# A change to a kernel

A Trainium2 kernel in raw Bass. Each change is traced through the code before it is run; then its result is given, and at the end why.

## The inputs

From the reference program:

~~~python
D_MODEL = 1024
BATCH = 1
SEQ = 256
DEPTH = 2
DEC_BATCH = 8
DEC_SEQ = 4
PAST_LEN = 2048
PAGE_SIZE = 128
D_MIX = 2 * D_MODEL
D_POOL = D_MIX // 4
POOL_WINDOWS = (2, 4, 8, 16)
POOL_GROUPS = len(POOL_WINDOWS)
POOL_GROUP = D_POOL // POOL_GROUPS
POOL_BUF = max(POOL_WINDOWS) - 1
D_SSM = D_MIX - D_POOL
HEAD_DIM = 64
N_HEADS = D_SSM // HEAD_DIM
N_GROUPS = 4
HEADS_PER_GROUP = N_HEADS // N_GROUPS
D_STATE = 128
CONV_W = 4
CHUNK = 128
D_XBC = D_SSM + 2 * N_GROUPS * D_STATE
D_IN_PROJ = D_POOL + D_SSM + D_XBC + N_HEADS
D_FF = 2816
N_EXPERTS = 8
TOP_K = 2
D_FF_EXPERT = 2816
N_DENSE = (DEPTH + 1) // 2
N_MOE = DEPTH // 2
ALPHA = (2.0 * DEPTH) ** 0.25
BETA = (8.0 * DEPTH) ** -0.25
LN_EPS = 1e-5
RMS_EPS = 1e-6
kernel_name = "pool_ssd_hybrid_decode_step"
~~~

The reference program's inputs, by name, type and shape:

~~~text
x_prompt: float32 [1, 256, 1024]
x_sample: float32 [8, 4, 1024]
state_pool: float32 [2, 8, 15, 512]
state_conv: float32 [2, 8, 3, 2560]
state_ssm: float32 [2, 8, 24, 64, 128]
w_in: float32 [2, 1024, 4632]
conv_w: float32 [2, 4, 2560]
conv_b: float32 [2, 2560]
dt_bias: float32 [2, 24]
A_log: float32 [2, 24]
D_skip: float32 [2, 24]
ssm_norm_w: float32 [2, 1536]
pool_w: float32 [2, 4, 128, 128]
pool_scale: float32 [2, 512]
w_out: float32 [2, 2048, 1024]
ln1_g: float32 [2, 1024]
ln1_b: float32 [2, 1024]
ln2_g: float32 [2, 1024]
ln2_b: float32 [2, 1024]
ffn_w_gate: float32 [1, 1024, 2816]
ffn_w_up: float32 [1, 1024, 2816]
ffn_w_down: float32 [1, 2816, 1024]
router_w: float32 [1, 1024, 8]
router_b: float32 [1, 8]
moe_w_gate: float32 [1, 8, 1024, 2816]
moe_w_up: float32 [1, 8, 1024, 2816]
moe_w_down: float32 [1, 8, 2816, 1024]
~~~

## The kernel

This version passes the check below. Parts that the changes do not touch are left out, as marked.

~~~python
from contextlib import ExitStack
import numpy as np
import concourse.bass as bass
from concourse import mybir
F32 = mybir.dt.float32
F32R = mybir.dt.float32r
I32 = mybir.dt.int32
ALU = mybir.AluOpType
ACT = mybir.ActivationFunctionType
AX = mybir.AxisListType
P = 128
D = 1024
SEQ = 256
NB, DL = 8, 4
NS = NB * DL
T = SEQ + NS
KD = D // P
# ... lines 18 to 25 left out
NE = 8
# ... lines 27 to 80 left out
C_INVC = C_REV + NE
# ... lines 82 to 84 left out
def shape_constants():
# ... lines 86 to 89 left out
    same = (i[:, None] // DL == i[None, :] // DL) & (i[:, None] < NS) & (i[None, :] < NS)
# ... lines 91 to 95 left out
    c[:, C_REV:C_REV + NE] = NE - np.arange(NE)[None, :]
# ... lines 97 to 100 left out
    c[:NS, C_VAL + 2] = 1.0
# ... lines 102 to 115 left out
        self.sem, self.n, self.it, self.per = sem, 0, 0, 0
# ... lines 117 to 136 left out
        self.engine, self.own, self.last = engine, Count(sem), None
    def did(self, ins, event=None):
        c = event or self.own
        ins.then_inc(c.sem, 1)
        c.n += 1
        self.last = c
        return ins
    def sync(self):
        self.engine.wait_ge(self.last.sem, self.last.value())
def trunk(nc, x_prompt, x_sample, state_pool, state_conv, state_ssm, w_in, conv_w, conv_b, dt_bias, A_log, D_skip,
# ... lines 147 to 149 left out
    with ExitStack() as ctx:
# ... lines 151 to 158 left out
        def sem(name):
            if name not in sems:
                sems[name] = ctx.enter_context(nc.semaphore(name))
            return sems[name]
# ... lines 163 to 189 left out
        rw = m.take("rw", [P, KD, NE])
        rb = m.take("rb", [P, NE])
# ... lines 192 to 219 left out
        ecp = m.take("ecp", [P, ST, P + NS])
# ... lines 221 to 232 left out
        yst = [m3.take(f"yst{i}", [NS, GT * P]) for i in range(2)]
# ... lines 234 to 245 left out
        calone = m.take("calone", [P, NB * (NS + DL)])
# ... lines 247 to 264 left out
        xtokh = m.take("xtokh", [P, 3, D], F32R)
        xtokl = m.take("xtokl", [P, 3, D], F32R)
        acc = m.take("acc", [P, 3, D])
# ... lines 268 to 270 left out
        back = m.take("back", [P, 3 * P], F32R)
# ... lines 272 to 277 left out
        gbc = m.take("gbc", [P, D])
        bbc = m.take("bbc", [P, D])
        gslot = m.take("gslot", [P, 8])
        rt = {n: m.take("rt_" + n, [P, 3, NE]) for n in ("lg", "c1", "oh1", "lg2", "c2", "oh2", "G", "M", "t")}
        posm = m.take("posm", [P, 3, NE + 1])
        r3 = {n: m.take("r3_" + n, [P, 8]) for n in ("v1", "r1", "v2", "r2", "d", "e", "g1", "g2", "st0", "st1", "mv", "rs")}
        cnti = m.take("cnti", [P, 8], I32)
        stat = m.take("stat", [P, 12])
        bank = [ctx.enter_context(nc.psum_tensor(f"bank{i}", [P, 512], F32)) for i in range(8)]
# ... lines 287 to 305 left out
        def split_lo(dve, u):
            dve.wait_ge(hi_done, u.n + 1)
            nc.vector.tensor_tensor(lo[u.slot][:, :], raw[u.slot][:, :], hi[u.slot][:, :].bitcast(F32),
                                    ALU.subtract).then_inc(split_done, 1)
# ... lines 310 to 317 left out
        def zero(out, n, m_=P):
            nc.tensor.matmul(out, zer[:, 0:m_], zer[:, 0:1].to_broadcast([P, n]), start=True, stop=False, skip_group_check=True)
        def add(out, a, b, stop=False):
# ... lines 321 to 335 left out
        def _(sp):
# ... lines 337 to 344 left out
            first(xin[0:NS, 2, :], x_sample.rearrange("b t d -> (b t) d"))
# ... lines 346 to 358 left out
            first(rb[:, :], router_b[0:1, :].to_broadcast([P, NE]))
# ... lines 360 to 400 left out
            def expert(j, u, e):
                kind, c, h = EXPERT[j]
                f0, w = FCH[c]
                if isinstance(e, int):
                    e = slice(e, e + 1)
# ... lines 406 to 415 left out
            with sp.Fori(0, NE) as e:
                for j in range(U_EXP):
                    expert(j, Unit(U_MOE + j, e, U_EXP), e)
            for j in range(AHEAD):
                expert(j, Unit(U_MOE + NE * U_EXP + j), 0)
            sp.wait_ge(sem("count_ready"), 1)
            over = sp.value_load(cnti[0:1, 0:1], min_val=0, max_val=T)
            with sp.If(over > P):
                for r in range(2):
                    b = U_MOE + NE * U_EXP * (1 + r)
                    with sp.Fori(0, NE - 1) as e:
                        for j in range(AHEAD, U_EXP + AHEAD):
                            expert(j % U_EXP, Unit(b + j, e, U_EXP), e + j // U_EXP)
                    for j in range(AHEAD, U_EXP + AHEAD):
                        expert(j % U_EXP, Unit(b + (NE - 1) * U_EXP + j), (NE - 1 + j // U_EXP) % NE)
            for a in range(3):
                sp.wait_ge(sem("out_ready"), a + 1)
                if a < 2:
                    sp.dma_start(y_prompt[0, P * a:P * a + P, :], acc[:, a, :]).then_inc(sem("y_stored"), 16)
                else:
                    sp.dma_start(y_sample.rearrange("b t d -> (b t) d"), acc[0:NS, 2, :])\
# ... lines 437 to 441 left out
        def _(pool):
# ... lines 443 to 451 left out
            for l in range(DEPTH):
# ... lines 453 to 465 left out
                if l:
                    pool.wait_ge(sem("x_ready"), 16 + KD)
# ... lines 468 to 490 left out
                for b in range(3):
                    n = P if b < 2 else NS
                    q = 3 * l + b
                    pool.wait_ge(sem("cb_ready"), q + 1)
                    for g in range(N_GRP):
                        k = 4 * q + g
                        if g == 2:
# ... lines 498 to 501 left out
                            if b == 2:
                                for r in (NS, 2 * NS):
# ... lines 504 to 514 left out
                def blocked(g):
# ... lines 516 to 521 left out
                    ev.did(nc.gpsimd.tensor_tensor(
                        bblk[0:NS, :, :], btok[0:NS, g:g + 1, :].to_broadcast([NS, NB, P]),
                        cst[0:NS, C_BM:C_BM + NB].unsqueeze(2).to_broadcast([NS, NB, P]), ALU.mult), blkm)
# ... lines 525 to 531 left out
                def summed(g):
                    pool.wait_ge(sem("sq_done"), 5 * l + g + 1)
                    for t in (1, 2):
                        if t == 2:
                            ev.sync()
                        ev.did(nc.gpsimd.tensor_tensor(sq[:, GT * g, 0:SEQ], sq[:, GT * g, 0:SEQ],
                                                       sq[:, GT * g + t, 0:SEQ], ALU.add), sqm if t == 2 else None)
# ... lines 539 to 547 left out
            pool.wait_ge(sem("x_ready"), 32)
            pool.dma_start(gbc[:, :], ln2_g[1:2, :].to_broadcast([P, D])).then_inc(sem("ln_bc"), 16)
            pool.dma_start(bbc[:, :], ln2_b[1:2, :].to_broadcast([P, D])).then_inc(sem("ln_bc"), 16)
        @block.scalar
        def _(act):
# ... lines 553 to 555 left out
            def did(ins, name=None):
                if name is None:
                    return ev.did(ins)
                if name not in C:
                    C[name] = Count(sem(name))
                return ev.did(ins, C[name])
# ... lines 562 to 567 left out
            for k in range(KD):
                act.wait_ge(sem("xt_turned"), k + 1)
                did(A.copy(xT[:, k, :], bank[k][:, 0:T]))
                did(A.copy(xh[:, k, :], bank[k][:, 0:T]), "x_done")
            for l in range(DEPTH):
# ... lines 573 to 575 left out
                for h in range(2):
                    w = slice(HD * h, HD * h + HD)
                    did(A.copy(dsk[l][w, :], dskb[l][w, h:NH:2]))
            did(A.activation(expA[:, :], alog[0][:, :], ACT.Exp), "params_ready")
            for l in range(DEPTH):
# ... lines 581 to 657 left out
                for bl in range(3):
                    n = P if bl < 2 else NS
# ... lines 660 to 664 left out
                    for g in range(N_GRP + 1):
# ... lines 666 to 668 left out
                        if g:
# ... lines 670 to 672 left out
                            if bl == 0:
                                act.wait_ge(sem("ecp_mm"), 4 * l + g)
                                did(A.activation(ecp[:, GT * (g - 1):GT * g, :],
                                                 bank[7][:, 0:GT * (P + NS)].rearrange("p (t c) -> p t c", t=GT),
# ... lines 677 to 686 left out
                def by_token(g):
# ... lines 688 to 690 left out
                    did(A.copy(yst[g % 2][:, :], bank[6][0:NS, 0:GT * P]), "yst_ready")
# ... lines 692 to 730 left out
                def norm(v):
# ... lines 732 to 737 left out
                    for d in range(KD):
                        act.wait_ge(sem("ln_scaled"), KD * v + d + 1)
                        bias = par_b[l][:, off + d:off + d + 1]
                        did(A.activation(xT[:, d, :], res[:, d, :], ACT.Identity, bias=bias))
                        did(A.activation(xh[:, d, :], res[:, d, :], ACT.Identity, bias=bias), "x_done")
                norm(2 * l)
                b += U_WOUT
                if l == 0:
                    def silus(up, s):
                        act.wait_ge(used, up.n + RING)
                        did(A.activation(sg[s][:, 0, :], bank[4 * s][:, 0:T], ACT.Silu))
                        did(A.activation(sg[s][:, 1, :], bank[4 * s + 1][:, 0:T], ACT.Silu), "silu_done")
                    def upper(s, f, nth):
                        act.wait_ge(sem("hf_done"), nth + 2)
                        did(A.copy(hh[:, f, :], hf[s][:, :, :]), "hh_done")
                    with act.Fori(0, 3) as i:
                        with ev.own.loop(i, 3, 3), C.setdefault("silu_done", Count(sem("silu_done"))).loop(i, 3, 3), \
                                C.setdefault("hh_done", Count(sem("hh_done"))).loop(i, 3, 3):
                            for j in range(3):
                                split_hi(act, Unit(b + 2 * j + AHEAD, i, 6))
                                silus(Unit(b + 2 * j + 1, i, 6), FFN_SET[j])
                                split_hi(act, Unit(b + 2 * j + 1 + AHEAD, i, 6))
                                upper(FFN_SET[j], bass.ds(6 * i + 2 * j, 2), 3 * i + j)
                    for j in range(9, 11):
                        split_hi(act, Unit(b + 2 * j + AHEAD))
                        silus(Unit(b + 2 * j + 1), FFN_SET[j])
                        split_hi(act, Unit(b + 2 * j + 1 + AHEAD))
                        upper(FFN_SET[j], slice(2 * j, 2 * j + 2), j)
                    b += U_GU
                    with act.Fori(0, 3) as i:
                        for j in range(3):
                            split_hi(act, Unit(b + j + AHEAD, i, 3))
# ... lines 770 to 779 stand in the diff
            act.wait_ge(sem("rt_diff"), 1)
            did(A.activation(r3["e"][:, 0:3], r3["d"][:, 0:3], ACT.Exp), "rt_exp")
            def gathered(it):
                for h in range(2):
                    act.wait_ge(sem("xg_mm"), 2 * it + h + 1)
                    did(A.copy(xgh[:, 4 * h:4 * h + 4, :], bank[2 * h][:, :].rearrange("p (k s) -> p k s", k=4)),
                        "xgh_done")
            def outputs(last):
                act.wait_ge(used, last)
                for h in range(2):
                    did(A.activation(yh[:, 512 * h:512 * h + 512], bank[5 + h][:, :], ACT.Copy,
                                     scale=gslot[:, 0:1]), "yh_done")
            def item(it, b, e, per):
                def unit(j):
                    return Unit(b + j, e, per)
                def turned(c):
                    n = FCH[c][1] // P
                    act.wait_ge(sem("hT_mm"), 6 * it + c + 1)
                    did(A.copy(hTh[c % 2][:, 0:n, :], bank[4][:, 0:P * n].rearrange("p (f s) -> p f s", s=P)),
                        "hTh_done")
                for j in range(U_EXP):
# ... lines 801 to 810 left out
                    if j == J_BACK:
                        act.wait_ge(sem("back_mm"), it + 1)
                        did(A.copy(back[:, 0:T], bank[7][:, 0:T]), "back_done")
                        did(A.copy(gslot[:, 0:1], bank[7][:, T:T + 1]), "back_done")
# ... lines 815 to 818 left out
            def items(base):
                names = dict(xgh_done=2, back_done=2, hTh_done=6, gate_done=6, yh_done=2)
                with act.Fori(0, NE) as e:
                    with ExitStack() as loops:
                        for name, per in names.items():
                            loops.enter_context(C.setdefault(name, Count(sem(name))).loop(e, per, NE))
                        item(e + base, U_MOE + base * U_EXP, e, U_EXP)
                outputs(Unit(U_MOE + (base + NE) * U_EXP - 1).multiplied)
# ... lines 827 to 830 left out
            with act.If(over > P):
                for r in range(2):
                    items(NE * (r + 1))
            for a in range(3):
                n = P if a < 2 else NS
                act.wait_ge(sem("fin_var"), a + 1)
                did(A.activation(r3["rs"][0:n, a:a + 1], r3["rs"][0:n, a:a + 1], ACT.Sqrt), "fin_sqrt")
        @block.vector
        def _(dve):
# ... lines 840 to 842 left out
            def did(ins, name=None):
                if name is None:
                    return ev.did(ins)
                if name not in C:
                    C[name] = Count(sem(name))
                return ev.did(ins, C[name])
# ... lines 849 to 858 left out
            for k in range(KD):
                dve.wait_ge(sem("x_done"), k + 1)
                did(V.tensor_tensor(xl[:, k, :], xT[:, k, :], xh[:, k, :].bitcast(F32), ALU.subtract), "x_ready")
            for j in range(AHEAD):
                split_lo(dve, Unit(j))
            for l in range(DEPTH):
# ... lines 865 to 869 left out
                def conv_tile(c, cc, nth):
                    dve.wait_ge(sem("tile_out"), tile_out(l, nth + 1))
                    for k in range(1, CW):
                        if k > 1:
                            ev.sync()
                        did(V.scalar_tensor_tensor(conv[:, c, 0:COUT], xpad[:, c, k:k + COUT],
                                                   pa[:, cc(R_CW + XT * k)], conv[:, c, 0:COUT], ALU.mult, ALU.add),
# ... lines 877 to 885 left out
                for c in range(18, 20):
                    conv_tile(slice(c, c + 1), lambda r, c=c: slice(c + r, c + r + 1), c)
# ... lines 888 to 891 left out
                did(V.tensor_tensor(D3["v"], bank[7][:, 0:72].rearrange("p (b h) -> p b h", b=3),
                                    bias_h[l][:, :].unsqueeze(1).to_broadcast([P, 3, NH]), ALU.add))
# ... lines 894 to 898 left out
                did(V.tensor_scalar(D3["s2"], D3["e"], 2.0, None, ALU.add))
# ... lines 900 to 907 left out
                for k in (15, 13, 11, 9, 7, 5, 3):
                    ev.sync()
                    did(V.scalar_tensor_tensor(D3["p"], D3["p"], 1.0 / k, D3["s2"], ALU.add, ALU.mult))
                ev.sync()
                did(V.scalar_tensor_tensor(D3["p"], D3["p"], 1.0, D3["s"], ALU.add, ALU.mult))
                did(V.tensor_scalar(D3["a"], D3["v"], 0.0, None, ALU.max))
                ev.sync()
                did(V.scalar_tensor_tensor(D3["dt"], D3["p"], 2.0, D3["a"], ALU.mult, ALU.add))
# ... lines 916 to 919 left out
                def pooling(g, w):
# ... lines 921 to 929 left out
                    did(V.tensor_tensor(pdiff[:, g, 0:SEQ], pdiff[:, g, 0:SEQ], upad[:, g, PB:PB + SEQ],
                                        ALU.subtract))
                    did(V.tensor_tensor(by_sample(pdiff[:, g, SEQ:T]), by_sample(pdiff[:, g, SEQ:T]),
                                        upad[:, g, PS0:].rearrange("p (b k) -> p b k", k=PSEG)[:, :, PB:],
                                        ALU.subtract), "pdiff_done")
                for j in range(6):
                    split_lo(dve, Unit(b + 12 + j + AHEAD))
                    if j == 0:
                        dve.wait_ge(sem("tile_out"), tile_out(l, XT + N_GRP))
                        src, L = upad, PLINE
                        for step, w in enumerate(WINDOWS):
# ... lines 941 to 943 left out
                            did(V.tensor_tensor(out[:, step:N_GRP, lo_:L], src[:, step:N_GRP, lo_:L],
                                                src[:, step:N_GRP, lo_ - half:L - half], ALU.add))
                            ev.sync()
                            src = out
                    for g in ((0,), (1,), (2, 3), (), (), ())[j]:
                        pooling(g, WINDOWS[g])
                    if j == 3:
                        dve.wait_ge(sem("cum_mm"), l + 1)
                        did(V.tensor_copy(D3["cum"], bank[7][:, 128:200].rearrange("p (b h) -> p b h", b=3)))
                        did(V.tensor_copy(D3["tot"], bank[7][:, 256:328].rearrange("p (b h) -> p b h", b=3)))
                        ev.sync()
                        did(V.tensor_tensor(D3["ew"], D3["tot"], D3["cum"], ALU.subtract), "ew_arg")
                        dve.wait_ge(sem("cumh"), l + 1)
                        did(V.tensor_tensor(cumTl[0:NH, :], cumT[0:NH, :], cumTh[0:NH, :].bitcast(F32), ALU.subtract),
                            "cuml")
                for bl in range(3):
                    n = P if bl < 2 else NS
                    q = 3 * l + bl
                    def exponents(g):
                        k = 4 * q + g
                        dve.wait_ge(sem("bc_mm"), k + 1)
                        if g >= 2 or bl:
                            dve.wait_ge(sem("ydiag_mm"), k - 1)
                        for x in range(HG):
                            h = HG * g + x
# ... lines 969 to 975 stand in the diff
                            dve.wait_ge(sem("ydiag_mm"), 4 * q)
                        dve.wait_ge(sem("x_turned"), 3 * q + j + 1)
                        did(V.tensor_tensor(xdt[0:n, 512 * j:512 * j + 512].rearrange("p (h d) -> p h d", d=HD),
# ... lines 979 to 984 stand in the diff
                    did(V.tensor_tensor(cbT[0:n, :, 0:n], bank[4][0:n, 0:4 * n].rearrange("p (g c) -> p g c", g=4),
                                        (tri if bl < 2 else tri2)[0:n, 0:n].unsqueeze(1).to_broadcast([n, 4, n]),
                                        ALU.mult), "cb_ready")
                    for g in range(1, N_GRP):
                        exponents(g)
                    if bl == 1:
                        for g in range(N_GRP):
                            dve.wait_ge(sem("yoff1_mm"), N_GRP * l + g + 1)
                            dve.wait_ge(sem("y_diag"), 4 * q + g + 1)
                            yy = y[:, GT * g:GT * g + GT, P:2 * P]
                            yt = ytmp[:, :].rearrange("p (t c) -> p t c", t=GT)
                            did(V.tensor_tensor(yt, bank[(6, 4)[g % 2]][:, 0:GT * P].rearrange("p (t c) -> p t c", t=GT),
                                                ecp[:, GT * g:GT * g + GT, 0:P], ALU.mult), "yoff1_done")
                            ev.sync()
                            did(V.tensor_tensor(yy, yy, yt, ALU.add))
                            ev.sync()
                        hv = hT[:, :].rearrange("p (h d) -> p h d", d=HD)
                        did(V.tensor_tensor(hv, hv, dts["etot"][:, 1, :].unsqueeze(2).to_broadcast([P, NH, HD]),
                                            ALU.mult))
                        ev.sync()
                        for g in range(N_GRP):
                            dve.wait_ge(sem("state_mm"), 8 * l + 4 + g + 1)
                            hg = hT[:, 384 * g:384 * g + 384]
                            did(V.tensor_tensor(hg, hg, bank[g][:, 0:384], ALU.add), "h2_done")
                dve.wait_ge(sem("y_diag"), 12 * (l + 1))
                for t in range(ST):
                    dve.wait_ge(sem("h0_turned"), ST * l + t + 1)
                    dve.wait_ge(sem("update_mm"), ST * l + t + 1)
                    for i in range(NB):
                        hv = h0[t % 3][:, i, :]
                        last_token = P + DL * i + DL - 1
                        did(V.scalar_tensor_tensor(hv, hv, ecp[:, t, last_token:last_token + 1],
                                                   bank[4 + i // 4][:, P * (i % 4):P * (i % 4) + P],
                                                   ALU.mult, ALU.add), "state_new" if i == NB - 1 else None)
                    did(V.scalar_tensor_tensor(y[:, t, 0:SEQ], xact[:, t, 0:SEQ], dsk[l][:, t:t + 1], y[:, t, 0:SEQ],
                                               ALU.mult, ALU.add))
# ... lines 1021 to 1025 left out
                did(V.tensor_tensor(yt, xact[:, 0:ST, SEQ:T], dsk[l][:, :].unsqueeze(2).to_broadcast([P, ST, NS]),
                                    ALU.mult))
                ev.sync()
                did(V.tensor_tensor(ys, ys, yt, ALU.add))
                dve.wait_ge(sem("yst_turned"), N_GRP * (l + 1))
                ev.sync()
                did(V.tensor_tensor(yt, bank[7][:, 0:ST * NS].rearrange("p (t c) -> p t c", t=ST),
                                    ecp[:, :, P:P + NS], ALU.mult))
                ev.sync()
                did(V.tensor_tensor(ys, ys, yt, ALU.add))
# ... lines 1036 to 1039 left out
                for t in (1, 2):
                    did(V.tensor_tensor(sg3[:, :, 0, :], sg3[:, :, 0, :], sg3[:, :, t, :], ALU.add),
# ... lines 1042 to 1044 left out
                for g in range(N_GRP):
                    dve.wait_ge(sem("rms_mm"), N_GRP * l + g + 1)
                    did(V.tensor_scalar(rms[:, g, :], bank[g][:, 0:T], 1.0 / (GT * P), RMS_EPS, ALU.mult, ALU.add),
# ... lines 1048 to 1056 left out
                for g in range(N_GRP + 1):
                    dve.wait_ge(sem("mixh_done"), 5 * l + g + 1)
                    if g == 0:
                        did(V.tensor_tensor(mixl[:, 0:N_GRP, :], plo[:, :, :], mixh[:, 0:N_GRP, :].bitcast(F32),
                                            ALU.subtract), "mix_ready")
                    else:
                        a0 = N_GRP + GT * (g - 1)
                        did(V.tensor_tensor(mixl[:, a0:a0 + GT, :], y[:, GT * (g - 1):GT * g, :],
                                            mixh[:, a0:a0 + GT, :].bitcast(F32), ALU.subtract), "mix_ready")
# ... lines 1066 to 1069 left out
                def norm(v, end_unit):
                    for d in range(KD):
# ... lines 1072 to 1075 left out
                        did(V.scalar_tensor_tensor(res[:, d, :], xT[:, d, :], ALPHA, bank[d][:, 0:T], ALU.mult,
                                                   ALU.add), "ln_res")
                    ev.sync()
                    dve.wait_ge(sem("ln_mean"), v + 1)
                    for h in range(2):
                        half = res[:, 4 * h:4 * h + 4, :]
                        did(V.scalar_tensor_tensor(half, bank[0][:, 0:T].unsqueeze(1).to_broadcast([P, 4, T]),
                                                   -1.0 / D, half, ALU.mult, ALU.add), "ln_cent")
                    dve.wait_ge(sem("ln_varmm"), v + 1)
                    did(V.tensor_scalar(lnt[:, 0, :], bank[1][:, 0:T], 1.0 / D, LN_EPS, ALU.mult, ALU.add), "ln_var")
# ... lines 1086 to 1089 left out
                    def low(d):
                        dve.wait_ge(sem("x_done"), KD * (v + 1) + d + 1)
                        did(V.tensor_tensor(xl[:, d, :], xT[:, d, :], xh[:, d, :].bitcast(F32), ALU.subtract),
                            "x_ready")
                    for d in range(KD):
                        did(V.scalar_tensor_tensor(res[:, d, :], res[:, d, :], par_b[l][:, off + d:off + d + 1],
                                                   lnt[:, 1, :], ALU.mult, ALU.mult), "ln_scaled")
# ... lines 1097 to 1103 left out
                if l == 0:
# ... lines 1105 to 1110 left out
                    def lower(s, f, nth):
                        dve.wait_ge(sem("hh_done"), nth + 1)
                        did(V.tensor_tensor(hl[:, f, :], hf[s][:, :, :], hh[:, f, :].bitcast(F32), ALU.subtract),
# ... lines 1114 to 1118 left out
                                dve.wait_ge(sem("silu_done"), 3 * i + j + 1)
                                product(Unit(b + 2 * j + 1, i, 6), FFN_SET[j], 3 * i + j)
                                split_lo(dve, Unit(b + 2 * j + 1 + AHEAD, i, 6))
                                lower(FFN_SET[j], bass.ds(6 * i + 2 * j, 2), 3 * i + j)
                    for j in range(9, 11):
                        split_lo(dve, Unit(b + 2 * j + AHEAD))
                        dve.wait_ge(sem("silu_done"), j + 1)
                        product(Unit(b + 2 * j + 1), FFN_SET[j], j)
                        split_lo(dve, Unit(b + 2 * j + 1 + AHEAD))
                        lower(FFN_SET[j], slice(2 * j, 2 * j + 2), j)
                    b += U_GU
                    with dve.Fori(0, 3) as i:
                        for j in range(3):
                            split_lo(dve, Unit(b + j + AHEAD, i, 3))
                    for j in range(9, U_DN):
                        split_lo(dve, Unit(b + j + AHEAD))
                    norm(1, Unit(b + U_DN - 1))
            R = {k: t[:, :, :] for k, t in rt.items()}
            def col(name):
                return r3[name][:, 0:3]
            def wide(name):
# ... lines 1140 to 1145 stand in the diff
            rev = cst[:, C_REV:C_REV + NE].unsqueeze(1).to_broadcast([P, 3, NE])
            for logits, v, c, r, oh in (("lg", "v1", "c1", "r1", "oh1"), ("lg2", "v2", "c2", "r2", "oh2")):
                ev.sync()
                did(V.tensor_reduce(col(v), R[logits], AX.X, ALU.max))
                ev.sync()
                did(V.tensor_tensor(R[c], R[logits], wide(v), ALU.is_equal))
                ev.sync()
                did(V.tensor_tensor(R[c], R[c], rev, ALU.mult))
                ev.sync()
                did(V.tensor_reduce(col(r), R[c], AX.X, ALU.max))
                ev.sync()
                did(V.tensor_tensor(R[oh], R[c], wide(r), ALU.is_equal))
                if oh == "oh1":
                    ev.sync()
                    did(V.scalar_tensor_tensor(R["lg2"], R["oh1"], -3e38, R["lg"], ALU.mult, ALU.add))
            ev.sync()
            did(V.tensor_tensor(col("d"), col("v2"), col("v1"), ALU.subtract), "rt_diff")
            dve.wait_ge(sem("rt_exp"), 1)
            did(V.tensor_scalar(col("g2"), col("e"), 1.0, None, ALU.add))
            ev.sync()
            did(V.reciprocal(col("g1"), col("g2")))
            ev.sync()
            did(V.tensor_tensor(col("g2"), col("e"), col("g1"), ALU.mult))
            did(V.tensor_tensor(R["t"], R["oh1"], wide("g1"), ALU.mult))
            ev.sync()
            did(V.tensor_tensor(R["G"], R["oh2"], wide("g2"), ALU.mult))
            ev.sync()
            did(V.tensor_tensor(R["G"], R["G"], R["t"], ALU.add))
            did(V.tensor_tensor(R["M"], R["oh1"], R["oh2"], ALU.add))
            ev.sync()
            did(V.tensor_tensor(R["M"], R["M"], cst[:, C_VAL:C_VAL + 3].unsqueeze(2).to_broadcast([P, 3, NE]),
                                ALU.mult), "marks_ready")
            dve.wait_ge(sem("pos_mm"), 1)
            did(V.scalar_tensor_tensor(posm[:, :, 0:NE], bank[7][:, 0:3 * NE].rearrange("p (a e) -> p a e", a=3), 1.0,
                                       R["M"], ALU.add, ALU.mult))
            did(V.tensor_reduce(r3["r1"][:, 3:4], bank[7][:, 64:64 + NE], AX.X, ALU.max))
            ev.sync()
            did(V.tensor_scalar(posm[:, :, NE:NE + 1], posm[:, :, 0:1], -1.0 - P, None, ALU.add))
# ... lines 1184 to 1198 stand in the diff
                    did(V.tensor_scalar(pick[:, a, :], iota, posm[:, a, e], None, ALU.is_equal), "pick_ready")
            def gathered(it):
                for h in range(2):
                    dve.wait_ge(sem("xgh_done"), 2 * it + h + 1)
                    did(V.tensor_tensor(xgl[:, 4 * h:4 * h + 4, :], bank[2 * h][:, :].rearrange("p (k s) -> p k s", k=4),
                                        xgh[:, 4 * h:4 * h + 4, :].bitcast(F32), ALU.subtract), "xgl_done")
            def outputs(s):
                for h in range(2):
                    dve.wait_ge(sem("yh_done"), 2 * s + h + 1)
                    w = slice(512 * h, 512 * h + 512)
                    did(V.scalar_tensor_tensor(yl[:, w], bank[5 + h][:, :], gslot[:, 0:1], yh[:, w].bitcast(F32),
                                               ALU.mult, ALU.subtract), "yl_done")
            def scattered(s, r, o):
                a, h = r // 2, r % 2
                n = P if a < 2 else NS
                w = slice(512 * h, 512 * h + 512)
                dve.wait_ge(sem("scat_mm"), 6 * s + r + 1)
                did(V.tensor_tensor(acc[0:n, a, w], acc[0:n, a, w], o[0:n, :], ALU.add), "acc_added")
            def item(it, s, b, e, per):
                def unit(j):
                    return Unit(b + j, e, per)
                def turned(c):
                    n = FCH[c][1] // P
                    dve.wait_ge(sem("hTh_done"), 6 * it + c + 1)
                    did(V.tensor_tensor(hTl[c % 2][:, 0:n, :], bank[4][:, 0:P * n].rearrange("p (f s) -> p f s", s=P),
                                        hTh[c % 2][:, 0:n, :].bitcast(F32), ALU.subtract), "hTl_done")
# ... lines 1225 to 1248 left out
            def items(base, r):
                with dve.Fori(0, NE) as e:
                    with loop(e, NE, pick_ready=3, xgl_done=2, hTl_done=6, h_ready=6, yl_done=2, acc_added=6):
                        item(e + base, e + base + r, U_MOE + base * U_EXP, e, U_EXP)
                s = base + NE + r
# ... lines 1254 to 1257 left out
            choose(slice(0, 1))
            gathered(0)
            dve.wait_ge(sem("acc_begun"), 6)
            items(0, 0)
            over = dve.value_load(cnti[0:1, 0:1], min_val=0, max_val=T)
            with dve.If(over > P):
                for r in range(2):
                    did(V.tensor_scalar(posm[:, :, :], posm[:, :, :], -float(P), None, ALU.add), "posm_next")
                    ev.sync()
                    items(NE * (r + 1), r + 1)
            dve.wait_ge(sem("ln_bc"), 32)
            for a in range(3):
                n = P if a < 2 else NS
                for h in range(2):
                    did(V.bn_stats(r3[f"st{h}"][0:n, 0:6], acc[0:n, a, 512 * h:512 * h + 512]))
                    ev.sync()
                    did(V.tensor_copy(stat[0:n, 6 * h:6 * h + 6], r3[f"st{h}"][0:n, 0:6]))
                ev.sync()
                did(V.bn_aggr(r3["mv"][0:n, 0:2], stat[0:n, :]))
                ev.sync()
                did(V.tensor_scalar(r3["rs"][0:n, a:a + 1], r3["mv"][0:n, 1:2], LN_EPS, None, ALU.add), "fin_var")
# ... lines 1279 to 1290 stand in the diff
            def mm(out, a, b_, start=True, stop=True):
                return M.matmul(out, a, b_, start=start, stop=stop, skip_group_check=True)
            def turn(out, in_, k=P):
                return M.transpose(out, in_, ident[0:k, 0:k])
            M.sem_inc(used, RING)
            pe.wait_ge(sem("in_loaded"), 16 * NL)
            for k in range(KD):
                for a in range(3):
                    n = P if a < 2 else NS
                    last = turn(bank[k][:, P * a:P * a + n], xin[0:n, a, P * k:P * k + P], n)
                last.then_inc(sem("xt_turned"), 1)
            for l in range(DEPTH):
                pe.wait_ge(sem("x_done"), 2 * l + 2)
                turn(bank[2 * l][:, 0:R_A], prow[l][0:R_A, 0, :], R_A).then_inc(sem("par_turned"), 1)
                turn(bank[2 * l + 1][:, 0:R_B], prow[l][0:R_B, 1, :], R_B).then_inc(sem("par_turned"), 1)
            pe.wait_ge(sem("params_ready"), 1)
            pe.wait_ge(sem("padded"), 1)
            for l in range(DEPTH):
                b = L_BASE[l]
                pe.wait_ge(sem("hist_in"), 32 * (l + 1))
                for c in range(XT):
# ... lines 1312 to 1316 left out
                def columns(u, j, free, x0=KD * 2 * l):
                    pe.wait_ge(split_done, u.n + RING + 1)
                    free()
                    for h in range(2):
                        for k in range(KD):
                            wh = view(hi[u.slot], 256)[:, k, P * h:P * h + P]
                            wl = view(lo[u.slot], 256)[:, k, P * h:P * h + P]
                            if h == 0:
                                pe.wait_ge(sem("x_ready"), x0 + k + 1)
# ... lines 1326 to 1332 left out
                zero(bank[7][:, 0:72], 72)
                for a in range(3):
                    n = P if a < 2 else NS
                    for k in range(KD):
                        last = add(bank[7][0:n, NH * a:NH * a + NH], xT[:, k, P * a:P * a + n], wdt[l][:, k, :],
# ... lines 1338 to 1345 left out
                for a in range(3):
                    mm(bank[7][:, 128 + NH * a:128 + NH * a + NH], tri if a < 2 else tri2, dA[:, a, :])
                    mm(bank[7][:, 256 + NH * a:256 + NH * a + NH], ones if a < 2 else blk2, dA[:, a, :])
                    n = P if a < 2 else NS
# ... lines 1350 to 1380 left out
                for bl in range(3):
                    n = P if bl < 2 else NS
                    q = 3 * l + bl
                    w = slice(P * bl, P * bl + n)
# ... lines 1385 to 1400 left out
                    def sums(g):
                        if g >= 2:
                            pe.wait_ge(sem("seg_ready"), 4 * q + g - 1)
                        for x in range(HG):
                            o = bank[2 * (g % 2) + x // 4][:, n * (x % 4):n * (x % 4) + n]
                            s_ = selc[:, HG * g + x:HG * g + x + 1].to_broadcast([P, P])
                            mm(o, s_, cumTh[:, w], True, False)
                            last = mm(o, s_, cumTl[:, w], False, True)
                        last.then_inc(sem("bc_mm"), 1)
                    def inside(g):
                        k = 4 * q + g
                        pe.wait_ge(sem("decay_masked"), k + 1)
                        pe.wait_ge(sem("y_diag"), k)
                        for x in range(HG):
                            h = HG * g + x
                            last = mm(bank[5][HD * (x % 2):HD * (x % 2) + HD, n * (x // 2):n * (x // 2) + n],
                                      xdt[0:n, HD * h:HD * h + HD], dec[g % 2][0:n, x, 0:n])
                        last.then_inc(sem("ydiag_mm"), 1)
                    def decays(g):
                        if g:
                            pe.wait_ge(sem("ecp_done"), N_GRP * l + g)
                        for t in range(GT * g, GT * g + GT):
                            for h in range(2):
                                last = mm(bank[7][HD * h:HD * h + HD, (P + NS) * (t % GT):(P + NS) * (t % GT + 1)],
                                          cst[:, C_ID + 2 * t + h:C_ID + 2 * t + h + 1].to_broadcast([P, HD]),
# ... lines 1426 to 1436 stand in the diff
                        if 1 < g + 1 < N_GRP:
                            sums(g + 1)
                        inside(g)
                        if bl == 0:
                            decays(g)
                    if bl == 1:
                        for g in range(N_GRP):
                            if g >= 2:
                                pe.wait_ge(sem("yoff1_done"), N_GRP * l + g - 1)
                            for t in range(GT):
                                last = mm(bank[(6, 4)[g % 2]][:, P * t:P * t + P], hT[:, P * (GT * g + t):P * (GT * g + t) + P],
                                          xact[:, ST + N_GRP + g, w])
                            last.then_inc(sem("yoff1_mm"), 1)
                    if bl < 2:
                        pe.wait_ge(sem("wx_ready"), q + 1)
                        pe.wait_ge(sem("seg_ready"), 4 * q + 4)
                        for g in range(N_GRP):
                            mm(bank[g][:, 0:384], btok[:, g, :], wx[:, 384 * g:384 * g + 384])\
                                .then_inc(sem("state_mm"), 1)
                pe.wait_ge(sem("y_diag"), 12 * (l + 1))
                for t in range(ST):
# ... lines 1458 to 1469 left out
                def outputs_turned(g):
                    pe.wait_ge(sem("yst_ready"), N_GRP * l + g + 1)
                    for t in range(GT * g, GT * g + GT):
                        last = turn(bank[7][:, NS * t:NS * t + NS], yst[g % 2][:, P * (t % GT):P * (t % GT) + P], NS)
# ... lines 1474 to 1477 left out
                for t in range(ST):
# ... lines 1479 to 1490 left out
                    for i in range(NB):
                        last = mm(bank[6][0:NS, P * (t % GT):P * (t % GT) + P], calone[:, NS * i:NS * i + NS],
# ... lines 1493 to 1502 left out
                def rows(u, mh, ml, k0, start, stop):
                    pe.wait_ge(split_done, u.n + RING + 1)
                    for kk in range(2):
                        for d in range(KD):
                            wh = view(hi[u.slot], D)[:, kk, P * d:P * d + P]
                            wl = view(lo[u.slot], D)[:, kk, P * d:P * d + P]
                            kx = bass.ds(k0 + kk, 1) if not isinstance(k0, int) else slice(k0 + kk, k0 + kk + 1)
                            last = three(bank[d][:, 0:T], wh, wl, mh[:, kx, :], ml[:, kx, :],
                                         start and kk == 0, stop and kk == 1)
                            if stop and kk == 1 and d < KD - 1:
                                last.then_inc(sem("row_done"), 1)
                    last.then_inc(used, 1)
                pe.wait_ge(sem("rms_in"), N_GRP * (l + 1))
                for j in range(U_WOUT):
                    group = 0 if 2 * j + 1 < N_GRP else 1 + (2 * j + 1 - N_GRP) // GT
                    pe.wait_ge(sem("mix_ready"), 5 * l + group + 1)
                    rows(Unit(b + j), mixh, mixl, 2 * j, j == 0, j == U_WOUT - 1)
                b += U_WOUT
                def norm(v):
                    for d in range(KD):
                        pe.wait_ge(sem("ln_res"), KD * v + d + 1)
                        last = mm(bank[0][:, 0:T], ones, res[:, d, :], d == 0, d == KD - 1)
                    last.then_inc(sem("ln_mean"), 1)
                    for d in range(KD):
# ... lines 1527 to 1536 stand in the diff
                        pe.wait_ge(sem("hf_done"), need)
                        for x in range(2):
                            columns(un(x), 4 * s + 2 * x, lambda: None, KD)
                    with pe.Fori(0, 3) as i:
                        for j in range(3):
                            pair(lambda x: Unit(b + 2 * j + x, i, 6), FFN_SET[j], 3 * i + (1, 0, 2)[j])
                    for j in range(9, 11):
                        pair(lambda x: Unit(b + 2 * j + x), FFN_SET[j], j)
                    b += U_GU
                    pe.wait_ge(sem("hl_done"), 12)
                    for d in range(KD):
                        zero(bank[d][:, 0:T], T)
                    with pe.Fori(0, 3) as i:
                        for j in range(3):
                            rows(Unit(b + j, i, 3), hh, hl, 6 * i + 2 * j, False, False)
# ... lines 1552 to 1567 stand in the diff
            pe.wait_ge(sem("marks_ready"), 1)
            Mk = rt["M"]
            zero(bank[7][:, 0:64 + NE], 64 + NE)
            for a in range(3):
                for b_ in range(a):
                    add(bank[7][:, NE * a:NE * a + NE], ones, Mk[:, b_, :])
                add(bank[7][:, NE * a:NE * a + NE], stri, Mk[:, a, :])
                last = add(bank[7][:, 64:64 + NE], ones, Mk[:, a, :], stop=(a == 2))
            last.then_inc(sem("pos_mm"), 1)
            pe.wait_ge(sem("xtokl_done"), 7)
            pe.wait_ge(sem("acc_begun"), 6)
            pe.wait_ge(sem("count_ready"), 1)
            def gather(it):
                pe.wait_ge(sem("pick_ready"), 3 * it + 3)
                for h in range(2):
                    for k in range(4 * h, 4 * h + 4):
                        for a in range(3):
                            n = P if a < 2 else NS
                            for x in (xtokh, xtokl):
                                last = mm(bank[2 * h][:, P * (k % 4):P * (k % 4) + P], x[0:n, a, P * k:P * k + P],
                                          pick[0:n, a, :], a == 0 and x is xtokh, a == 2 and x is xtokl)
                    last.then_inc(sem("xg_mm"), 1)
            def scatter(s, r, o):
                a, h = r // 2, r % 2
                w = slice(512 * h, 512 * h + 512)
                mm(o[:, :], back[:, P * a:P * a + P], yh[:, w], True, False)
                mm(o[:, :], back[:, P * a:P * a + P], yl[:, w], False, True).then_inc(sem("scat_mm"), 1)
# ... lines 1595 to 1598 left out
            def item(it, s, b, e, per):
# ... lines 1600 to 1610 left out
                for j in range(U_EXP):
# ... lines 1612 to 1646 left out
                    if j == J_BACK:
                        pe.wait_ge(sem("acc_added"), 6 * s + 7)
                        for a in range(3):
                            n = P if a < 2 else NS
# ... lines 1651 to 1658 left out
            def items(base, r):
                with pe.Fori(0, NE) as e:
                    item(e + base, e + base + r, U_MOE + base * U_EXP, e, U_EXP)
                s = base + NE + r
# ... lines 1663 to 1670 left out
            with pe.If(over > P):
                for r in range(2):
                    clear_outputs()
                    items(NE * (r + 1), r + 1)
# ... lines 1675 to 1693 left out
~~~

## The check

Each version is built for the chip and then run in the instruction-level simulator with its race detector on. The run must end, and the outputs must be finite and agree with the reference within bounds. A version can fail by a data race, a semaphore race, a deadlock, NaN or inf, wrong values, a read of memory that it has not written, or a refusal by the build. The simulator fills memory that was never written with NaN and refuses most reads of bytes that still belong to an earlier tile. The race detector takes semaphore waits and drains, with what follows from them, as order. Queue order serves between TensorE's matmuls and transposes, except in the row-tile case below; on another engine it does not order a compute instruction's write after an earlier compute instruction's read, whatever the distance. It also counts as data races, when nothing orders them, two engines on one PSUM bank and 32-partition quadrant, reads included; two matmuls from different row tiles of one tiling mode into one bank and quadrant; and two Pool instructions in which different Q7 cores both read or both write the same 16 partitions, the cores being counted from each operand's start partition. A wait on an engine's compute instruction covers its earlier compute instructions. Most reads of SBUF or PSUM bytes last written under another tensor's name are refused, padding included.

## Change 1, to the kernel above

~~~diff
--- before.py
+++ after.py
@@ -770,10 +770,10 @@
                     for j in range(9, U_DN):
                         split_hi(act, Unit(b + j + AHEAD))
                     norm(1)
-            for a in range(3):
-                n = P if a < 2 else NS
-                for h in range(2):
-                    act.wait_ge(sem("tok_turned"), 2 * a + h + 1)
+            for h in range(2):
+                for a in range(3):
+                    n = P if a < 2 else NS
+                    act.wait_ge(sem("tok_turned"), 3 * h + a + 1)
                     o = bank[2 * a + h][0:n, :]
                     did(A.copy(xtokh[0:n, a, 512 * h:512 * h + 512], o), "xtokh_done")
                     did(A.mul(acc[0:n, a, 512 * h:512 * h + 512], o, ALPHA), "acc_begun")
@@ -969,7 +969,6 @@
                             src = bank[2 * (g % 2) + x // 4][0:n, n * (x % 4):n * (x % 4) + n]
                             did(V.tensor_scalar(dec[g % 2][0:n, x, 0:n], src, dts["cum"][0:n, bl, h:h + 1], 0.0,
                                                 ALU.subtract, ALU.min), "seg_ready" if x == HG - 1 else None)
-                    exponents(0)
                     for j in range(3):
                         if bl and j == 0:
                             dve.wait_ge(sem("wx_ready"), q)
@@ -979,6 +978,7 @@
                                             bank[4 + j][0:n, :].rearrange("p (h d) -> p h d", d=HD),
                                             dts["dt"][0:n, bl, 8 * j:8 * j + 8].unsqueeze(2)
                                             .to_broadcast([n, 8, HD]), ALU.mult), "xdt_ready")
+                    exponents(0)
                     dve.wait_ge(sem("cb_mm"), q + 1)
                     if bl:
                         dve.wait_ge(sem("decay_masked"), 4 * q)
@@ -1140,6 +1140,15 @@
                 return r3[name][:, 0:3].unsqueeze(2).to_broadcast([P, 3, NE])
             for j in range(3):
                 dve.wait_ge(sem(f"state_out{j}"), 16 * (ST // 3) * DEPTH)
+            for h in range(2):
+                for a in range(3):
+                    n = P if a < 2 else NS
+                    dve.wait_ge(sem("acc_begun"), 3 * h + a + 1)
+                    w = slice(512 * h, 512 * h + 512)
+                    did(V.tensor_tensor(xtokl[0:n, a, w], bank[2 * a + h][0:n, :], xtokh[0:n, a, w].bitcast(F32),
+                                        ALU.subtract), "xtokl_done")
+            did(V.memset(gslot[:, :], 0.0))
+            did(V.memset(back[:, :].bitcast(F32), 0.0), "xtokl_done")
             dve.wait_ge(sem("logit_mm"), 1)
             did(V.tensor_tensor(R["lg"], bank[6][:, 0:3 * NE].rearrange("p (a e) -> p a e", a=3),
                                 rb[:, :].unsqueeze(1).to_broadcast([P, 3, NE]), ALU.add))
@@ -1184,15 +1193,6 @@
             ev.sync()
             did(V.tensor_scalar(posm[:, :, 0:NE], posm[:, :, 0:NE], -1.0, None, ALU.add))
             did(V.tensor_copy(cnti[:, 0:1], r3["r1"][:, 3:4]), "count_ready")
-            for a in range(3):
-                n = P if a < 2 else NS
-                for h in range(2):
-                    dve.wait_ge(sem("xtokh_done"), 2 * a + h + 1)
-                    w = slice(512 * h, 512 * h + 512)
-                    did(V.tensor_tensor(xtokl[0:n, a, w], bank[2 * a + h][0:n, :], xtokh[0:n, a, w].bitcast(F32),
-                                        ALU.subtract), "xtokl_done")
-            did(V.memset(gslot[:, :], 0.0))
-            did(V.memset(back[:, :].bitcast(F32), 0.0), "xtokl_done")
             ev.sync()
             def choose(e):
                 for a in range(3):
@@ -1279,12 +1279,11 @@
                 dve.wait_ge(sem("fin_sqrt"), a + 1)
                 did(V.reciprocal(r3["rs"][0:n, a:a + 1], r3["rs"][0:n, a:a + 1]))
                 ev.sync()
-                did(V.tensor_scalar(acc[0:n, a, :], acc[0:n, a, :], r3["mv"][0:n, 0:1], r3["rs"][0:n, a:a + 1],
-                                    ALU.subtract, ALU.mult))
-                ev.sync()
-                did(V.tensor_tensor(acc[0:n, a, :], acc[0:n, a, :], gbc[0:n, :], ALU.mult))
-                ev.sync()
-                did(V.tensor_tensor(acc[0:n, a, :], acc[0:n, a, :], bbc[0:n, :], ALU.add), "out_ready")
+                did(V.scalar_tensor_tensor(acc[0:n, a, :], acc[0:n, a, :], r3["mv"][0:n, 0:1], gbc[0:n, :],
+                                           ALU.subtract, ALU.mult))
+                ev.sync()
+                did(V.scalar_tensor_tensor(acc[0:n, a, :], acc[0:n, a, :], r3["rs"][0:n, a:a + 1], bbc[0:n, :],
+                                           ALU.mult, ALU.add), "out_ready")
         @block.tensor
         def _(pe):
             M = nc.tensor
@@ -1426,11 +1425,11 @@
                                           cumT[:, P:T])
                         last.then_inc(sem("ecp_mm"), 1)
                     sums(0)
-                    sums(1)
                     pe.wait_ge(sem("xdt_ready"), 3 * q + 1)
                     for g in range(N_GRP):
                         last = mm(bank[4][0:n, n * g:n * g + n], xact[:, ST + g, w], xact[:, ST + N_GRP + g, w])
                     last.then_inc(sem("cb_mm"), 1)
+                    sums(1)
                     pe.wait_ge(sem("xdt_ready"), 3 * (q + 1))
                     pe.wait_ge(sem("btok_ready"), q + 1)
                     for g in range(N_GRP):
@@ -1527,10 +1526,7 @@
                         pe.wait_ge(sem("ln_sq"), 2 * v + d // 4 + 1)
                         last = mm(bank[1][:, 0:T], ones, lsq[:, d, :], d == 0, d == KD - 1)
                     last.then_inc(sem("ln_varmm"), 1)
-                    if v == 2:
-                        pe.wait_ge(sem("x_ready"), KD * (v + 2))
-                    else:
-                        pe.wait_ge(sem("ln_scaled"), KD * v + 1)
+                    pe.wait_ge(sem("ln_scaled"), KD * v + 1)
                 norm(2 * l)
                 if l == 0:
                     def pair(un, s, need):
@@ -1552,16 +1548,16 @@
                     for j in range(9, U_DN):
                         rows(Unit(b + j), hh, hl, 2 * j, False, j == U_DN - 1)
                     norm(1)
-            for a in range(3):
-                n = P if a < 2 else NS
-                for k in range(KD):
+            zero(bank[6][:, 0:3 * NE], 3 * NE)
+            for k in range(KD):
+                pe.wait_ge(sem("x_done"), 3 * KD + k + 1)
+                for a in range(3):
+                    n = P if a < 2 else NS
                     last = turn(bank[2 * a + k // 4][0:n, P * (k % 4):P * (k % 4) + P], xT[:, k, P * a:P * a + n])
                     if k % 4 == 3:
                         last.then_inc(sem("tok_turned"), 1)
-            zero(bank[6][:, 0:3 * NE], 3 * NE)
-            for a in range(3):
-                n = P if a < 2 else NS
-                for k in range(KD):
+                for a in range(3):
+                    n = P if a < 2 else NS
                     last = add(bank[6][0:n, NE * a:NE * a + NE], xT[:, k, P * a:P * a + n], rw[:, k, :],
                                stop=(a == 2 and k == KD - 1))
             last.then_inc(sem("logit_mm"), 1)
~~~

### Trace

1. Hunks in order.
(a) Act token copies: loop becomes h outer, a inner, with wait `tok_turned` 3h+a+1; banks 2a+h, `xtokh`, `acc`.
(b, c) DVE `exponents(0)` moves from before the `xdt` loop to after it; banks 0, 1, 4 to 6, `dec[0]`, `xdt`.
(d, e) DVE `xtokl` loop and the two memsets move before the `logit_mm` wait, and wait on `acc_begun` instead of `xtokh_done`.
(f) Final layer norm: three DVE ops become two `scalar_tensor_tensor`.
(g) PE `sums(1)` moves after the `cb_mm` matmuls; banks 2, 3, 4.
(h) PE `norm`: the `x_ready` wait for v == 2 is dropped in favour of `ln_scaled`.
(i) PE turns and router matmuls are interleaved per k, each behind `x_done` 3*KD+k+1; banks 0 to 6.

2. Hunk (a) against (i), counts. PE increments `tok_turned` inside the a loop when k % 4 == 3. At k=3, a=0,1,2 gives 1,2,3 for banks 0,2,4. At k=7 it gives 4,5,6 for banks 1,3,5. Act waits 3h+a+1: h=0 gives 1,2,3 on banks 0,2,4, and h=1 gives 4,5,6 on banks 1,3,5. Each wait names the increment that ends the bank it reads. With tok_turned at 1, PE may be writing bank 2 (k=3, a=1) while Act reads bank 0. From k=4 on PE writes 1,3,5 and 6, while Act reads only 0,2,4 until count 4. At count 4, bank 1 is complete and PE is on 3, 5 or 6. No bank is shared.

3. Hunk (i), data. Act raises `x_done` 8 times at the start and 8 per norm v=0,1,2, so norm(2) produces 25 to 32. PE waits 24+k+1, which is 25 for k=0, 28 for k=3 and 32 for k=7. The increment sits on the `xh` copy, issued after the activation that writes `xT[:, d, :]`, and a wait covers earlier instructions. `xT` slice k is therefore written before the turn and before `add(... xT[:, k ...], rw[:, k, :])`.

4. Banks overwritten by (i). Could DVE still be reading banks 0 to 7 for norm(2)? PE waits `ln_scaled` 17 first. The DVE reads of `bank[d]` (`ln_res`), of `bank[0]` (`ln_cent`) and of `bank[1]` (`ln_var`) all precede the first `ln_scaled`. So `zero(bank[6])` and the first turn into bank 0 are ordered. This wait replaces `x_ready` for the banks.

5. Accumulation in bank 6. `zero` is one start matmul over 24 columns and all 128 partitions. The adds then go without start, and a takes columns 8a to 8a+7. The interleaved transposes clear bits only in banks 0 to 5. By the Trainium skill's page on PSUM, the zero region is one bank, so bank 6 keeps its bits. `last` after the loop is the k=7, a=2 add, carrying stop and `logit_mm`. The values match the old ones.

6. Dropped `x_ready` 32. What did it order? DVE `low(d)` reads `xT` and `xh` and writes `xl`, while PE only reads `xT`, which is harmless. Act now writes `xtokh` and `acc` when PE has seen only `x_done` 28, so DVE may still be in `ln_scaled` d=4..7 or in `low`. That matters if `xtokh`, `acc` or `xtokl` share bytes with `res`, `lnt`, `xl` or `xh`. The lines that set the arenas are left out. `res`, `xT`, `xh` and `xl` serve every norm in both layers, which suggests bytes outside the phase areas, but that is not shown. This stays as residual risk. Pool keeps its own wait, `x_ready` 32, before loading `gbc`.

7. Hunk (d), DVE `xtokl`. It waits `acc_begun` 3h+a+1. Act issues the `xtokh` copy and then the `acc` mul from the same bank, so at that count both Act reads of bank 2a+h are over. Act goes on to another bank: DVE on 0 while Act is on 2, and DVE on 4 while Act is on 1. `xtokh` is written by then. No bank conflict follows, whereas a wait on `xtokh_done` here would have met the mul.

8. Could the moved block deadlock? DVE waits on Act, Act on `tok_turned`, PE on `x_done`, Act on `ln_scaled`, and DVE has already issued all of those. The `state_out` waits stood before it already. PE needs `xtokl_done` 7: six subtractions plus the `back` memset make seven. Memset of `back` and `gslot`: Act's later writes follow `back_mm`, which PE issues after `xtokl_done` 7. Gather overwrites banks 0 and 2 after `xtokl_done` 7 and `acc_begun` 6.

9. Place vacated in (e). After `posm` and `cnti`, `ev.sync()` now waits on `count_ready`, the last DVE increment, which also covers the earlier `posm` write. `choose` then reads a complete `posm`.

10. Hunks (b, c, g), first block q=0. PE: `sums(0)` into banks 0,1; wait `xdt_ready` 1; cb into bank 4; `sums(1)` into 2,3. DVE: `x_turned` 1 to 3, reads banks 4,5,6, `xdt_ready` 1 to 3; then `exponents(0)` waits `bc_mm` 1 and reads banks 0,1; then `cb_mm` 1. PE writes bank 4 only after `xdt_ready` 1, when DVE has left it. `sums(1)` touches 2,3 while DVE is on 0,1 or 4. DVE `exponents(1)` waits `bc_mm` 2, which PE reaches without `seg_ready`, because `sums` waits only for g >= 2.

11. Middle block q=1. `xdt` waits `wx_ready` 1 and `ydiag_mm` 4, both from block 0, which PE and Pool finish without block 1's exponents. `exponents(0)`, k=4, waits `ydiag_mm` 3, already met, so `dec[0]` is free. PE's state matmuls of block 0 on banks 0 to 3 and their readers lie before `sums(0)`; the guard is among left-out lines, but `sums(1)` only moves later. In q=5 the waits are 5 and 20, the same pattern. `x_turned` sits in left-out PE lines. The per-semaphore order on each engine is unchanged, so no count is met by a different increment.

12. Does `xdt` lose cover for its `dt` operand at bl=0? `D3["dt"]` was written before several `ev.sync()` calls, including the ones around `cum`. Covered. For `cum`, `exponents(0)` comes later than before, so its cover is no weaker. Whether `xdt` overlays older bytes is not printed.

13. Hunk (f). First op: (acc − mean)·g; second: ·rs + b. The product equals the old (acc − mean)·rs·g + b apart from rounding. `mv` and `rs` are [n,1] scalars in SBUF, and all operands start at partition 0, so the two-input quadrant warning does not bite. `ev.sync()` stands between reciprocal and first op, and again between the two. The next `bn_aggr` on `mv` follows syncs past the first op. `gbc` and `bbc` are loaded behind `ln_bc` 32. SP stores after `out_ready`.

14. Weighing. Counts, banks and values all agree in the printed lines. The riskiest new access is DVE's read of bank 2a+h right behind Act, closed by `dve.wait_ge(sem("acc_begun"), 3 * h + a + 1)`. The remaining doubt is memory overlay around the dropped `x_ready` wait, which would show as a data race. The forecast is a pass.

Verdict before the run: it passes the check (chance of passing: 74 in 100).

### Result

The version passed the check.

## Why change 1 passed

A near version failed with a data race:

~~~text
PsumBankConflict: PSUM bank conflict (core 0): DVE READ(bank0) and the earlier Activation READ(bank0) both use PSUM bank 0, partitions 0-31, and nothing orders them: the earlier instruction is Activation instruction #666 and engine DVE is only synchronized with Activation instructions through #665.
Prior Instruction I-3213 : ACT Activation out=[dt.float32@acc_151_set:[[3072, 128], [1, 512]]] in=[dt.float32@bank0_set:[[512, 128], [1, 512]], 0, 1.4142135623730951, 0] func=ActivationFunctionType.Identity  update:S[acc_begun]++1
[cut]
~~~

From that version to this one:

~~~diff
--- before.py
+++ after.py
@@ -1144,5 +1144,5 @@
                 for a in range(3):
                     n = P if a < 2 else NS
-                    dve.wait_ge(sem("xtokh_done"), 3 * h + a + 1)
+                    dve.wait_ge(sem("acc_begun"), 3 * h + a + 1)
                     w = slice(512 * h, 512 * h + 512)
                     did(V.tensor_tensor(xtokl[0:n, a, w], bank[2 * a + h][0:n, :], xtokh[0:n, a, w].bitcast(F32),
~~~

The riskiest place is DVE's new read of `bank[2 * a + h]` right behind Act. Act reads each such bank twice: first `A.copy(xtokh[...], o)` with `xtokh_done`, then `A.mul(acc[...], o, ALPHA)` with `acc_begun`. The line that keeps it right is `dve.wait_ge(sem("acc_begun"), 3 * h + a + 1)`, which counts the second read.

The near version waited on `xtokh_done` there. Its message names the pair: DVE READ(bank0) against Activation #666, the `acc` multiply, with DVE synchronized only through #665, likely the `xtokh` copy. The rule comes from the stated check and the message: reads by two engines on one bank and quadrant conflict unless ordered.

The kernel before the change also used `xtokh_done`, but its block stood after `dve.wait_ge(sem("rt_exp"), 1)`. Act issues that Exp after every `acc_begun` multiply, so the wait covered them all. Moving the block up lost that cover.

The indices agree too. PE raises `tok_turned` to 1, 2, 3 for banks 0, 2, 4 at k=3, and to 4, 5, 6 for banks 1, 3, 5 at k=7. Act waits 3h+a+1 in the same order, and DVE follows it. At each count the bank is finished by PE and, for DVE, by Act as well.

The trace in hindsight. Step 7 decided it, and foresaw the near version's conflict with the multiply. Step 6 is false in "DVE may still be in `ln_scaled` d=4..7": Act's own norm loop waits `ln_scaled` up to 24 before any token copy, so only `low` can still be running. Step 10, "while DVE is on 0,1 or 4", omits banks 5 and 6, which the `xdt` loop also reads; `sums(1)` at q=0 uses 2 and 3, so nothing changes.

The overlay doubt of step 6 and the `xdt` overlay doubt of step 12 rested on left-out lines; the pass settles both for the simulator. Step 11 also rested on left-out lines for the state-matmul guard and `x_turned`. A run on the chip: not run.

To carry over. When a PSUM read is moved earlier behind another engine that reads the same bank twice, check that its wait counts the second read, and list which later wait had covered it at the old place.
